# A change to a kernel

A Trainium2 kernel in Tile for eight cores. Each change is traced through the code before it is run; then its result is given, and at the end why.

## The reference

~~~python
import jax, jax.numpy as jnp
from jax import lax
import numpy as np
D_MODEL = 1024
BATCH = 1
SEQ = 256
DEPTH = 2
HEAD_DIM = 64
N_Q_HEADS = 8
N_KV_HEADS = 2
GQA_GROUP = N_Q_HEADS // N_KV_HEADS
ATTN_WIDTH = N_Q_HEADS * HEAD_DIM
KV_WIDTH = N_KV_HEADS * HEAD_DIM
WINDOW = 128
BLOCK = 128
CONV_WIDTH = D_MODEL - ATTN_WIDTH
CONV_KERNEL = 31
IN_PROJ_WIDTH = ATTN_WIDTH + 2 * KV_WIDTH + 2 * CONV_WIDTH
D_FF_DENSE = 2816
N_EXPERTS = 8
TOP_K = 2
D_FF_EXPERT = 3584
N_DENSE = (DEPTH + 1) // 2
N_MOE = DEPTH // 2
NORM_EPS = 1e-6
kernel_name = "hybrid_swa_sink_conformer_moe"
def rms_norm(x, g):
    xf = x.astype(jnp.float32)
    y = xf * lax.rsqrt(jnp.mean(xf * xf, axis=-1, keepdims=True) + NORM_EPS)
    return (y * g.astype(jnp.float32)).astype(x.dtype)
def layer_norm(x, g, b):
    xf = x.astype(jnp.float32)
    mu = jnp.mean(xf, axis=-1, keepdims=True)
    var = jnp.mean(jnp.square(xf - mu), axis=-1, keepdims=True)
    y = (xf - mu) * lax.rsqrt(var + NORM_EPS)
    return (y * g.astype(jnp.float32) + b.astype(jnp.float32)).astype(x.dtype)
def alibi_slopes():
    h = jnp.arange(1, N_Q_HEADS + 1, dtype=jnp.float32)
    return jnp.exp2(-8.0 * h / N_Q_HEADS)
def sliding_window_attention(q, k, v, sinks):
    B, S = q.shape[0], q.shape[1]
    nb = S // BLOCK
    qb = q.reshape(B, nb, BLOCK, N_KV_HEADS, GQA_GROUP, HEAD_DIM)
    def band(t):
        t = t.reshape(B, nb, BLOCK, N_KV_HEADS, HEAD_DIM)
        prev = jnp.pad(t, ((0, 0), (1, 0), (0, 0), (0, 0), (0, 0)))[:, :-1]
        return jnp.concatenate([prev, t], axis=2)
    kb, vb = band(k), band(v)
    scores = jnp.einsum('bnqkgd,bnskd->bnkgqs', qb, kb,
                        preferred_element_type=jnp.float32) * (HEAD_DIM ** -0.5)
    dist = (jnp.arange(BLOCK)[:, None] + BLOCK) - jnp.arange(2 * BLOCK)[None, :]
    valid = (dist >= 0) & (dist < WINDOW)
    first_blk_pad = (jnp.arange(nb)[:, None, None] == 0) & (jnp.arange(2 * BLOCK) < BLOCK)[None, None, :]
    valid = valid[None] & ~first_blk_pad
    slopes = alibi_slopes().reshape(N_KV_HEADS, GQA_GROUP)
    scores = scores - slopes[:, :, None, None] * dist.astype(jnp.float32)
    scores = jnp.where(valid[None, :, None, None], scores, -jnp.inf)
    sink = jnp.broadcast_to(sinks.astype(jnp.float32).reshape(N_KV_HEADS, GQA_GROUP, 1, 1),
                            scores.shape[:-1] + (1,))
    probs = jax.nn.softmax(jnp.concatenate([scores, sink], axis=-1), axis=-1)[..., :-1]
    out = jnp.einsum('bnkgqs,bnskd->bnqkgd', probs.astype(v.dtype), vb)
    return out.reshape(B, S, ATTN_WIDTH)
def conformer_conv(u, gate, w_dw, b_dw, ln_g, ln_b):
    h = u * jax.nn.sigmoid(gate)
    hp = jnp.pad(h, ((0, 0), (CONV_KERNEL - 1, 0), (0, 0)))
    h = lax.conv_general_dilated(hp, w_dw[:, None, :].astype(h.dtype), window_strides=(1,),
                                 padding='VALID', dimension_numbers=('NWC', 'WIO', 'NWC'),
                                 feature_group_count=CONV_WIDTH) + b_dw
    h = layer_norm(h, ln_g, ln_b)
    return jax.nn.silu(h)
def dense_swiglu(h, w_gate, w_up, w_down):
    return (jax.nn.silu(h @ w_gate) * (h @ w_up)) @ w_down
def moe_swiglu(h, w_router, w_gate, w_up, w_down):
    B, S, D = h.shape
    t = h.reshape(-1, D)
    logits = (t @ w_router).astype(jnp.float32)
    top_v, top_i = lax.top_k(logits, TOP_K)
    top_w = jax.nn.softmax(top_v, axis=-1)
    combine = jnp.sum(jax.nn.one_hot(top_i, N_EXPERTS, dtype=jnp.float32) * top_w[..., None], axis=1)
    out = jnp.zeros_like(t)
    for e in range(N_EXPERTS):
        y = (jax.nn.silu(t @ w_gate[e]) * (t @ w_up[e])) @ w_down[e]
        out = out + combine[:, e:e + 1].astype(t.dtype) * y
    return out.reshape(B, S, D)
def setup_float32(seed: int = 0) -> dict:
    key = jax.random.key(0)
    ks = jax.random.split(key, 24)
    f32 = jnp.float32
    nrm = lambda k, shape, scale: jax.random.normal(k, shape, f32) * scale
    return {
        "x": nrm(ks[0], (BATCH, SEQ, D_MODEL), 1.0),
        "attn_norm_g": 1.0 + nrm(ks[1], (DEPTH, D_MODEL), 0.02),
        "w_in": nrm(ks[2], (DEPTH, D_MODEL, IN_PROJ_WIDTH), D_MODEL ** -0.5),
        "q_norm_g": 1.0 + nrm(ks[3], (DEPTH, HEAD_DIM), 0.02),
        "k_norm_g": 1.0 + nrm(ks[4], (DEPTH, HEAD_DIM), 0.02),
        "sinks": nrm(ks[5], (DEPTH, N_Q_HEADS), 0.5),
        "conv_w": nrm(ks[6], (DEPTH, CONV_KERNEL, CONV_WIDTH), CONV_KERNEL ** -0.5),
        "conv_b": nrm(ks[7], (DEPTH, CONV_WIDTH), 0.02),
        "conv_ln_g": 1.0 + nrm(ks[8], (DEPTH, CONV_WIDTH), 0.02),
        "conv_ln_b": nrm(ks[9], (DEPTH, CONV_WIDTH), 0.02),
        "w_out": nrm(ks[10], (DEPTH, D_MODEL, D_MODEL), D_MODEL ** -0.5),
        "ffn_norm_g": 1.0 + nrm(ks[11], (DEPTH, D_MODEL), 0.02),
        "dense_w_gate": nrm(ks[12], (N_DENSE, D_MODEL, D_FF_DENSE), D_MODEL ** -0.5),
        "dense_w_up": nrm(ks[13], (N_DENSE, D_MODEL, D_FF_DENSE), D_MODEL ** -0.5),
        "dense_w_down": nrm(ks[14], (N_DENSE, D_FF_DENSE, D_MODEL), D_FF_DENSE ** -0.5),
        "w_router": nrm(ks[15], (N_MOE, D_MODEL, N_EXPERTS), D_MODEL ** -0.5),
        "moe_w_gate": nrm(ks[16], (N_MOE, N_EXPERTS, D_MODEL, D_FF_EXPERT), D_MODEL ** -0.5),
        "moe_w_up": nrm(ks[17], (N_MOE, N_EXPERTS, D_MODEL, D_FF_EXPERT), D_MODEL ** -0.5),
        "moe_w_down": nrm(ks[18], (N_MOE, N_EXPERTS, D_FF_EXPERT, D_MODEL), D_FF_EXPERT ** -0.5),
    }
def reference_float32(x, attn_norm_g, w_in, q_norm_g, k_norm_g, sinks, conv_w, conv_b, conv_ln_g,
              conv_ln_b, w_out, ffn_norm_g, dense_w_gate, dense_w_up, dense_w_down,
              w_router, moe_w_gate, moe_w_up, moe_w_down):
    B, S, _ = x.shape
    o_k = ATTN_WIDTH
    o_v = o_k + KV_WIDTH
    o_c = o_v + KV_WIDTH
    o_g = o_c + CONV_WIDTH
    for layer in range(DEPTH):
        h = rms_norm(x, attn_norm_g[layer])
        proj = h @ w_in[layer]
        q = proj[..., :o_k].reshape(B, S, N_Q_HEADS, HEAD_DIM)
        k = proj[..., o_k:o_v].reshape(B, S, N_KV_HEADS, HEAD_DIM)
        v = proj[..., o_v:o_c].reshape(B, S, N_KV_HEADS, HEAD_DIM)
        q = rms_norm(q, q_norm_g[layer])
        k = rms_norm(k, k_norm_g[layer])
        attn_out = sliding_window_attention(q, k, v, sinks[layer])
        conv_out = conformer_conv(proj[..., o_c:o_g], proj[..., o_g:], conv_w[layer],
                                  conv_b[layer], conv_ln_g[layer], conv_ln_b[layer])
        x = x + jnp.concatenate([attn_out, conv_out], axis=-1) @ w_out[layer]
        h = rms_norm(x, ffn_norm_g[layer])
        if layer % 2 == 0:
            i = layer // 2
            x = x + dense_swiglu(h, dense_w_gate[i], dense_w_up[i], dense_w_down[i])
        else:
            i = layer // 2
            x = x + moe_swiglu(h, w_router[i], moe_w_gate[i], moe_w_up[i], moe_w_down[i])
    return x
_drawn_inputs = setup_float32
def setup_float32(seed=0):
    import zlib
    import numpy as np
    out = dict(_drawn_inputs(seed))
    spreads = {}
    factors = {'q_norm_g': 3.058, 'k_norm_g': 5.324, 'sinks': 2.879}
    for name, (base, spread) in spreads.items():
        noise = np.random.default_rng([zlib.crc32(name.encode()), seed]).standard_normal(out[name].shape)
        drawn = base * np.exp(spread * noise) if base else spread * noise
        out[name] = __import__('jax').numpy.asarray(drawn.astype(out[name].dtype))
    for name, factor in factors.items():
        out[name] = (out[name] * factor).astype(out[name].dtype)
    return out
def setup_inputs():
    return {k: jnp.asarray(v).astype(jnp.bfloat16) for k, v in setup_float32(0).items()}
def reference(**inputs):
    out = reference_float32(**{k: v.astype(jnp.float32) for k, v in inputs.items()})
    return jax.tree.map(lambda v: v.astype(jnp.bfloat16), out)
~~~

## The kernel

This version passes the check below. Parts that the changes do not touch are left out, as marked.

~~~python
import numpy as np
from concourse import bass, mybir
F32 = mybir.dt.float32
F16 = mybir.dt.float16
BF16 = mybir.dt.bfloat16
U32 = mybir.dt.uint32
I32 = mybir.dt.int32
ACT = mybir.ActivationFunctionType
ALU = mybir.AluOpType
AX = mybir.AxisListType
ALL8 = ("core_a", "core_b", "hbm")
GROUPS = [list(range(8))]
P = 128
T = 256
KD = 8
FF = 352
FF_TILES = [(0, 128), (128, 128), (256, 96)]
NFE = 28
EPS = 1e-6
WINDOW = 4
WINDOW_LAST = 7
LAST_SPLIT = (0, 8, 16, 24, 28)
WARM_START = 8
WARM = 4
def input_shard_spec():
    return {
        "sinks": (None, ALL8),
        "conv_w": (None, None, ALL8),
# ... lines 29 to 38 left out
        "moe_w_down": (None, ALL8, None, None),
    }
def _bf16(a):
    import ml_dtypes
    return a.astype(ml_dtypes.bfloat16)
def _core_table():
    i = np.arange(128)[:, None].astype(np.float64)
    j1 = np.arange(256)[None, :]
    d1 = i + 128 - j1
    tab = np.zeros((8, 128, 258), np.float32)
    for h in range(8):
        s = 2.0 ** (-(h + 1))
        tab[h, :, 0:256] = np.where((d1 >= 0) & (d1 < 128), -s * d1, -1e30)
        tab[h, :, 256] = h
    return _bf16(tab)
def _const_table():
    c = np.zeros((128, 576), np.float32)
    c[:, 0:128] = np.eye(128)
    c[:, 128:192] = np.eye(128)[:, 0:64] + np.eye(128)[:, 64:128]
    c[:, 192:320] = np.triu(np.ones((128, 128)), 1)
    c[:, 320:576] = np.arange(256)[None, :]
    return _bf16(c)
def kernel(tc, ins, outs):
    nc = tc.nc
    out = outs[0]
    pid = nc.partition_id()
    core_tab = nc.inline_tensor(_core_table(), name="core_tab")
    const_tab = nc.inline_tensor(_const_table(), name="const_tab")
    kv = pid // 4
    lo, hi = slice(0, 64), slice(64, 128)
    with (
        tc.sbuf_pool(name="cst", bufs=1) as cp,
        tc.sbuf_pool(name="moew", bufs=1) as wp,
        tc.psum_pool(name="ps", bufs=7) as pp,
        tc.psum_pool(name="warm", bufs=1) as wpp,
    ):
        def psum(shape, dt=F32, name="ps"):
            return pp.tile(shape, dt, tag="ps", name=name)
        def ct(shape, dt, name):
            return cp.tile(shape, dt, name=name)
        ident = ct([P, P], F32, "ident")
        ident16 = ct([P, P], F16, "ident16")
        cst = ct([P, 192], BF16, "cst")
        cst2 = ct([P, 384], BF16, "cst2")
        identb = cst[:, 0:128]
        stacked = cst[:, 128:192]
        tri = cst2[:, 0:128]
        iota256 = cst2[:, 128:384]
        ones_b = ct([P, P], BF16, "ones_b")
        ones_f = ct([P, 1], F32, "ones_f")
        xT = ct([P, T], F32, "xT")
        xtail = ct([P, 2, P], F32, "xtail")
        scat = ct([P, 2, T], BF16, "scat")
        xe = ct([P, KD, T], BF16, "xe")
        wr = ct([P, KD, 8], BF16, "wr")
        half_neg = ct([P, 4], F32, "half_neg")
        pwarm = wpp.tile([P, 512], F32, name="pwarm")
        n_i = ct([1, 1], I32, "n_i")
        wgate = wp.tile([P, KD, 3584], BF16, name="wgate")
        wup = wp.tile([P, KD, 3584], BF16, name="wup")
        lp_cm = tc.sbuf_pool(name="layers", bufs=1, side="right")
        lp = lp_cm.__enter__()
        zp_cm = tc.sbuf_pool(name="layer0", bufs=1)
        zp = zp_cm.__enter__()
        def lt(shape, dt, name, tag=None):
            return lp.tile(shape, dt, name=name, tag=tag or name)
        def zt(shape, dt, name, tag=None):
            return zp.tile(shape, dt, name=name, tag=tag or name)
# ... lines 107 to 113 left out
        rows_c = lt([16, 128], BF16, "rows_c")
        rows_g = lt([8, 128], BF16, "rows_g")
        hs = lt([P, 288], F16, "hs")
        g1_16 = lt([P, 1], BF16, "g1_16")
        convb = lt([1, 2, 64], BF16, "convb")
        sink16 = lt([P, 2], BF16, "sink16")
        per_core = lt([P, 258], BF16, "per_core")
        engines = (
            mybir.EngineType.PE,
            mybir.EngineType.Activation,
            mybir.EngineType.DVE,
            mybir.EngineType.SP,
            mybir.EngineType.Pool,
        )
        order_cm = tc.manual_schedule(engines=set(engines))
        order_cm.__enter__()
        x_in = ins["x"][0].rearrange("(t p) d -> p t d", p=P)
        nc.vector.memset(rows_c[:], 0.0)
        nc.vector.memset(rows[:], 0.0)
        nc.gpsimd.memset(hs[:], 0.0)
        nc.sync.dma_start(out=xb[0][:], in_=x_in[:, 0, :])
        nc.scalar.dma_start(out=cst[:], in_=const_tab[:, 0:192])
        nc.scalar.dma_start(out=rows_g[:], in_=ins["attn_norm_g"][0].rearrange("(k p) -> k p", p=P))
        nc.sync.dma_start(out=xb[1][:], in_=x_in[:, 1, :])
        nc.vector.memset(ones_b[:], 1.0)
        nc.vector.memset(ones_f[:], 1.0)
        nc.vector.memset(half_neg[:], -0.5)
        act_ready = lt([1, 1], F32, "act_ready")
        nc.scalar.activation(act_ready[:], half_neg[0:1, 0:1], ACT.Exp)
        def load_conv_w(eng, l, dst, o):
            eng.dma_start(out=dst[o : o + 15, :], in_=ins["conv_w"][l, 0:30].rearrange("(i two) c -> i (two c)", two=2))
            eng.dma_start(out=dst[o + 15 : o + 16, 0:64], in_=ins["conv_w"][l, 30:31])
        load_conv_w(nc.scalar, 0, rows_c, 0)
        nc.gpsimd.dma_start(out=rows[11:13, 0:64], in_=ins["q_norm_g"][:, :])
        nc.gpsimd.dma_start(out=rows[13:15, 0:64], in_=ins["k_norm_g"][:, :])
        nc.gpsimd.dma_start(out=rows[15:17, 0:64], in_=ins["conv_ln_g"][:, :])
        nc.gpsimd.dma_start(out=rows[17:19, 0:64], in_=ins["conv_ln_b"][:, :])
        nc.gpsimd.dma_start(out=rows[9:11, :], in_=ins["ffn_norm_g"][:, :])
        load_conv_w(nc.gpsimd, 1, rows, 19)
        nc.gpsimd.dma_start(out=convb[:], in_=ins["conv_b"].rearrange("(o l) c -> o l c", o=1))
        with nc.allow_non_contiguous_dma(reason="small vectors"):
            nc.gpsimd.dma_start(out=sink16[:], in_=ins["sinks"].rearrange("l o -> o l").to_broadcast([P, 2]))
            nc.gpsimd.dma_start(
                out=g1_16[:], in_=ins["attn_norm_g"][1, bass.ds(pid * 128, 128)].rearrange("(p o) -> p o", o=1)
            )
        stream, queue = [], []
        data_dep = mybir.DependencyInfo(mybir.DependencyClass.Sync, mybir.DependencyReason.DATA)
        def feed(n, after=None, window=WINDOW):
            first = True
            while n > 0 and queue:
                dst, src, size = queue.pop(0)
# ... lines 165 to 167 left out
                for earlier, s in reversed(stream):
                    flying += s
                    if flying >= window:
                        tc.add_manual_dep(ld.ins, earlier.ins.name, data_dep, reason="bound the loads in flight")
                        break
                if first and after is not None:
                    tc.add_manual_dep(ld.ins, after.ins.name, data_dep, reason="leave the queues to the exchange")
                first = False
                stream.append((ld, size))
        def chunk(dst, src, size=1):
            queue.append((dst, src, size))
        def load_win(l, load):
            w = ins["w_in"][l].rearrange("(k p) c -> p k c", p=P)
            for c, src in (
                (0, pid * 64),
                (64, kv * 64 + 512),
                (128, kv * 64 + 640),
                (192, pid * 64 + 768),
                (256, pid * 64 + 1280),
            ):
                load(wmix[l][:, :, c : c + 64], w[:, :, bass.ds(src, 64)])
        def load_wo(l):
            chunk(wo[l][lo], ins["w_out"][l, 0:512].rearrange("(r p) c -> p r c", p=64))
            chunk(wo[l][hi], ins["w_out"][l, 512:1024].rearrange("(r p) c -> p r c", p=64))
        load_win(0, lambda dst, src: nc.sync.dma_start(out=dst, in_=src))
        chunk(cst2[:], const_tab[:, 192:576])
        chunk(per_core[:], core_tab[bass.ds(pid, 1)].rearrange("o p f -> (o p) f"))
        load_wo(0)
        for k in range(0, KD, 4):
            for w, nm in ((dwg, "dense_w_gate"), (dwu, "dense_w_up")):
                chunk(w[:, k : k + 4, :], ins[nm][0].rearrange("(k p) c -> p k c", p=P)[:, k : k + 4, :])
        feed(100)
        for i, (o, n) in enumerate(FF_TILES):
            chunk(dwd[0:n, i, :], ins["dense_w_down"][0, o : o + n])
        load_win(1, chunk)
        load_wo(1)
        wg_src = ins["moe_w_gate"][0, 0].rearrange("(k p) f -> p k f", p=P)
        wu_src = ins["moe_w_up"][0, 0].rearrange("(k p) f -> p k f", p=P)
        wd_src = ins["moe_w_down"][0, 0].rearrange("(k p) d -> p k d", p=P)
        for c in range(7):
            s = slice(c * 512, (c + 1) * 512)
            step = 2 if c < 4 else 4
            for w, src in ((wgate, wg_src), (wup, wu_src)):
                for k in range(0, KD, step):
                    chunk(w[:, k : k + step, s], src[:, k : k + step, s], step // 2)
        def warm(n):
            for _ in range(n):
                nc.tensor.matmul(
                    pwarm[:], lhsT=ones_b[:], rhs=ones_b[:].unsqueeze(1).to_broadcast([P, 4, P]), start=True, stop=True
                )
        def rsqrt(dst, src, n):
            nc.gpsimd.tensor_tensor(out=dst, in0=src, in1=half_neg[:, 0:n], op=ALU.pow)
        xg = [lt([P, KD, P], F16, f"xg{t}") for t in range(2)]
        vx = lt([P, 2], F32, "vx")
        rs = ct([P, 2], F32, "rs")
        rsh = lt([P, 2], F32, "rsh")
        warm(WARM_START)
        vec_g = lt([P, 8], F32, "vec_g")
        pvg = psum([P, 8], BF16)
        nc.tensor.transpose(pvg[:], rows_g[:], identb[0:8, 0:8])
        nc.vector.tensor_copy(ident[:], identb)
        nc.vector.tensor_copy(ident16[:], identb)
        nc.vector.tensor_copy(vec_g[:], pvg[:])
        ss0 = lt([P, 2], F32, "ss0")
        junk = zt([P, 1024], F32, "junk", "junk")
        def square(t):
            nc.scalar.activation(junk[:], xb[t][:], ACT.Square, accum_out=ss0[:, t : t + 1])
        square(0)
        vecs = lt([P, 35], F32, "vecs")
# ... lines 237 to 239 left out
        lnh = lt([64, 4], F32, "lnh")
        me = lt([P, 1], F32, "me")
        sink = lt([P, 2], F32, "sink")
        diag = [zt([P, 16, 64], BF16, "diag0"), lt([P, 16, 64], BF16, "diag1")]
        g_att1 = g_att1_t[:]
        g_ffn = [vecs[:, 9:10], vecs[:, 10:11]]
        def make_diag(l, taps, eng):
            eng.tensor_tensor(
                out=diag[l][:],
                in0=stacked.unsqueeze(1).to_broadcast([P, 16, 64]),
                in1=taps.unsqueeze(2).to_broadcast([P, 16, 64]),
                op=ALU.mult,
            )
# ... lines 253 to 262 left out
        pvc = psum([P, 16], BF16)
        nc.tensor.transpose(pvc[:], rows_c[:], identb[0:16, 0:16])
        nc.vector.tensor_copy(taps0[:], pvc[:])
        make_diag(0, taps0[:], nc.vector)
        def vectors():
            pvec = psum([P, 64], BF16)
            nc.tensor.transpose(pvec[:, 0:35], rows[:], identb[0:35, 0:35])
            nc.vector.tensor_copy(vecs[:], pvec[:, 0:35])
            nc.vector.scalar_tensor_tensor(
                out=gqk[:], in0=vecs[lo, 11:13], scalar=0.125, in1=vecs[lo, 13:15], op0=ALU.mult, op1=ALU.mult
            )
            nc.vector.tensor_scalar(lnh[lo, :], vecs[lo, 15:19], 0.5, None, op0=ALU.mult)
        def own_transpose():
            pt = psum([P, T], BF16)
            for t in range(2):
                nc.tensor.transpose(pt[:, t * P : (t + 1) * P], xb[t][:, bass.ds(pid * 128, 128)], identb)
            return pt
        def own_scales():
            nc.vector.tensor_copy(g_att1_t[:], g1_16[:])
            nc.vector.tensor_copy(me[:], per_core[:, 256:257])
        tsl = [slice(0, P), slice(P, 2 * P)]
        def first_stats():
            nc.vector.tensor_scalar(vx[:], ss0[:], 1.0 / 256, 4 * EPS, op0=ALU.mult, op1=ALU.add)
            rsqrt(rsh[:], vx[:], 2)
        def residual():
            pd = [psum([P, P]) for _ in range(2)]
            for t in range(2):
                nc.tensor.matmul(pd[t][:], lhsT=ident[:], rhs=xT[:, tsl[t]], start=True, stop=False)
            return pd
        def bcast(cc, dst, src, sem):
            return cc.remote_dma_broadcast_einops(dst, src, remote_sem=sem, repeat="R p f -> S p R f")
        def alltoall(cc, dst, src, sem):
            return cc.remote_dma_broadcast_einops(dst, src, remote_sem=sem, rearrange="R p S f -> S p R f")
        st_all = lt([P, KD, 2], F32, "st_all")
        def send_update(cc, sems, pd, accumulate, g, loads, first=None, pause=None, between=None, early_loads=False):
            st_own = lt([P, 2], F32, "st_own")
            sq = lt([P, T], F32, "xsq")
            incs = []
            pst = psum([P, 2])
            def square_sum(t):
                nc.tensor.matmul(pst[:, t : t + 1], lhsT=sq[:, tsl[t]], rhs=ones_f[:], start=True, stop=True)
# ... lines 304 to 327 left out
        def take_stats():
            nc.vector.tensor_reduce(out=vx[:], in_=st_all[:].rearrange("p r t -> p t r"), axis=AX.X, op=ALU.add)
            rsqrt(rsh[:], vx[:], 2)
        def take_scale():
            nc.vector.tensor_scalar(rs[:], rsh[:], 2.0, None, op0=ALU.mult)
        def project_in(l, t, width, c0):
            pp_t = psum([P, width])
            for k in range(KD):
                nc.tensor.matmul(
                    pp_t[:],
                    lhsT=xg[t][:, k, :],
                    rhs=wmix[l][:, k, c0 : c0 + width],
                    start=k == 0,
                    stop=k == KD - 1,
                )
            return pp_t
        def mixer(l, g_next, loads_stats, loads, first=None, begun=()):
# ... lines 345 to 380 left out
            for t in range(2):
# ... lines 382 to 390 left out
                for half in ph:
                    nc.tensor.transpose(half[:], ht[:].rearrange("p a c -> p (a c)"), ident16[:])
                nc.scalar.copy(hs[hi, 29 + t * P : 29 + (t + 1) * P], ph[1][hi, :])
                nc.vector.tensor_copy(hs[lo, 30 + t * P : 30 + (t + 1) * P], ph[0][lo, :])
            qT = lt([64, T], F32, "qT")
# ... lines 396 to 398 left out
            for t in range(2):
                nc.scalar.mul(v[:, t, :], pqkv[t][:, 128:192], rs[:, t : t + 1])
                qn = lt([P, 2, 64], F32, f"qn{t}")
                nc.vector.tensor_tensor(
                    out=qn[:],
                    in0=pqkv[t][:, 0:128].rearrange("p (a d) -> p a d", a=2),
                    in1=rq[:, t, :].unsqueeze(2).to_broadcast([P, 2, 64]),
                    op=ALU.mult,
                )
                qns.append(qn)
            if l == 0:
                pt_own = own_transpose()
                vectors()
                nc.vector.tensor_copy(sink[:], sink16[:])
            cv, pcs, pqt = [], [], []
            cst_own = lt([P, 12], F32, "cst_own")
            cst_all = lt([P, KD, 12], F32, "cst_all")
            for t in range(2):
                pc = psum([P, 64])
                for i in range(16):
                    nc.tensor.matmul(
# ... lines 420 to 422 left out
                        start=i == 0,
                        stop=False,
                    )
                nc.tensor.matmul(pc[:], lhsT=ones_b[0:1, :], rhs=convb[:, l, :], start=False, stop=True)
                pcs.append(pc)
                stats = nc.vector.bn_stats(cst_own[:, 6 * t : 6 * t + 6], pc[:])
# ... lines 429 to 433 left out
            for t in range(2):
                pq = psum([P, P])
                nc.tensor.transpose(pq[:], qns[t][:].rearrange("p a d -> p (a d)"), ident[:])
                pqt.append(pq)
            nc.vector.tensor_scalar(qT[:, tsl[0]], pqt[0][lo, :], gqk[:, l : l + 1], None, op0=ALU.mult)
            nc.scalar.copy(kT[:, tsl[1]], pqt[1][hi, :])
            nc.scalar.copy(kT[:, tsl[0]], pqt[0][hi, :])
            nc.vector.tensor_scalar(qT[:, tsl[1]], pqt[1][lo, :], gqk[:, l : l + 1], None, op0=ALU.mult)
            if l == 0:
                nc.vector.tensor_copy(xT[:], pt_own[:])
            with tc.collective(replica_groups=GROUPS, shared_outs=[cst_all[:]], sems=1) as cc:
                (s0,) = cc.sems
                i0 = cc.remote_dma_broadcast_einops(cst_all[:], cst_own[:], remote_sem=s0, repeat="R p f -> S p R f")
                cc.wait_inc(s0, i0, acquire=[cst_all[:]])
            feed(loads_stats, stats_ready)
            spans = (slice(0, 128), slice(128, 384))
            psc = [psum([P, 128]), psum([P, 256])]
            for t in range(2):
                nc.tensor.matmul(psc[t][:], lhsT=identb, rhs=per_core[:, 128 - 128 * t : 256], start=True, stop=False)
            nc.tensor.matmul(psc[0][:], lhsT=qT[:, 0:128], rhs=kT[:, 0:128], start=False, stop=True)
            nc.tensor.matmul(psc[1][:], lhsT=qT[:, 128:256], rhs=kT[:], start=False, stop=True)
            warm(3)
            mx = lt([P, 2], F32, "mx")
            nm = lt([P, 2], F32, "nm")
            sm = lt([P, 2], F32, "sm")
# ... lines 459 to 465 left out
            for t in range(2):
                u = slice(t, t + 1)
                nc.vector.tensor_reduce(out=mx[:, u], in_=psc[t][:], axis=AX.X, op=ALU.max)
                nc.vector.tensor_scalar(nm[:, u], mx[:, u], sink[:, l : l + 1], -1.0, op0=ALU.max, op1=ALU.mult)
                nc.scalar.activation(pr[:, spans[t]], psc[t][:], ACT.Exp, bias=nm[:, u], accum_out=sm[:, u])
                nc.scalar.activation(se[:, u], nm[:, u], ACT.Exp, bias=sink[:, l : l + 1])
            for t in range(2):
# ... lines 473 to 476 left out
            def transpose_probs(t):
                ppt = psum([P, 128 + 128 * t], F16)
                for i in range(1 + t):
                    o = (t + i) * P
                    nc.tensor.transpose(ppt[:, i * P : (i + 1) * P], pr[:, o : o + P], ident16[:])
                if t == 0:
                    nc.vector.tensor_copy(pT[:, spans[t]], ppt[:])
                else:
                    nc.scalar.copy(pT[:, spans[t]], ppt[:])
            def weigh(t):
                for i in range(1 + t):
                    o = (t + i) * P
                    nc.tensor.matmul(po[t][:], lhsT=pT[:, o : o + P], rhs=v[:, i, :], start=i == 0, stop=i == t)
            def total_probs(t):
                u = slice(t, t + 1)
                nc.vector.tensor_tensor(out=sm[:, u], in0=sm[:, u], in1=se[:, u], op=ALU.add)
                nc.vector.reciprocal(sm[:, u], sm[:, u])
# ... lines 494 to 499 left out
            def attn_out(t):
                nc.vector.tensor_scalar(pre[t][:, 0:64], po[t][:], sm[:, t : t + 1], None, op0=ALU.mult)
                nc.tensor.transpose(pat[:, tsl[t]], pre[t][:, 0:64], ident16[:])
            def conv_norm(t):
                nc.vector.tensor_scalar(
                    pre[t][:, 64:128], cv[t][:], mv[:, t, 0:1], cr[:, t : t + 1], op0=ALU.subtract, op1=ALU.mult
                )
            def conv_out(t):
                for half in pcv:
                    nc.tensor.transpose(half[:, tsl[t]], pre[t][:, 64:128], ident16[:])
                nc.scalar.activation(
                    ct2[t][lo, :], pcv[0][:, tsl[t]], ACT.Tanh, scale=lnh[lo, l : l + 1], bias=lnh[lo, 2 + l : 3 + l]
                )
                nc.vector.tensor_scalar(
                    cy[t][lo, :], pcv[1][:, tsl[t]], lnh[lo, l : l + 1], lnh[lo, 2 + l : 3 + l], op0=ALU.mult, op1=ALU.add
                )
            def attn_copy(t):
                nc.scalar.copy(cat_own[t][lo, :], pat[:, tsl[t]])
            def gate(t):
                return nc.vector.scalar_tensor_tensor(
                    out=cat_own[t][hi, :], in0=ct2[t][lo, :], scalar=1.0, in1=cy[t][lo, :], op0=ALU.add, op1=ALU.mult
                )
# ... lines 522 to 550 left out
                def project(t):
                    for r in range(KD):
                        nc.tensor.matmul(pd[t][:], lhsT=wo[l][:, r, :], rhs=cat[t][:, r, :], start=False, stop=r == KD - 1)
# ... lines 554 to 565 left out
        def dense_up(t):
            pg, pu = psum([P, FF]), psum([P, FF])
            for dst, w in ((pg, dwg), (pu, dwu)):
                for k in range(KD):
                    nc.tensor.matmul(dst[:], lhsT=xg[t][:, k, :], rhs=w[:, k, :], start=k == 0, stop=k == KD - 1)
            tg = zt([P, FF], F32, f"tg{t}")
            hm = zt([P, FF], F16, f"hm{t}")
            nc.scalar.activation(tg[:], pg[:], ACT.Tanh, scale=rsh[:, t : t + 1])
            nc.vector.scalar_tensor_tensor(out=tg[:], in0=tg[:], scalar=1.0, in1=pg[:], op0=ALU.add, op1=ALU.mult)
            nc.vector.scalar_tensor_tensor(
                out=hm[:], in0=tg[:], scalar=rs2[:, t : t + 1], in1=pu[:], op0=ALU.mult, op1=ALU.mult
            )
            return hm
        def dense_transpose(t, hm):
            pht = [psum([P, 2, P], F16), psum([96, P], F16)]
            for i, (o, n) in enumerate(FF_TILES):
                dst = pht[0][:, i, :] if i < 2 else pht[1][:]
                nc.tensor.transpose(dst, hm[:, o : o + n], ident16[:])
            nc.scalar.copy(hT[:, 0:2, tsl[t]], pht[0][:])
            nc.vector.tensor_copy(hT[0:96, 2, tsl[t]], pht[1][:])
        def dense_down(t, m):
            py = psum([P, 4, P])
            for j in range(4):
                for i, (o, n) in enumerate(FF_TILES):
                    nc.tensor.matmul(
                        py[:, j, :],
                        lhsT=dwd[0:n, i, (m + j) * P : (m + j + 1) * P],
                        rhs=hT[0:n, i, tsl[t]],
                        start=i == 0,
                        stop=i == 2,
                    )
            return py
        def keep_part(t, m, py):
            if m == 0:
                return nc.vector.tensor_copy(part[t][:, m : m + 4, :], py[:])
            return nc.scalar.copy(part[t][:, m : m + 4, :], py[:])
        make_diag(1, vecs[:, 19:35], nc.gpsimd)
        hm0 = dense_up(0)
        hm1 = dense_up(1)
        with tc.collective(
            replica_groups=GROUPS, shared_outs=[z[:] for z in (*recv, *xg, st_all)], sems=5
        ) as cc:
            sems = cc.sems
            dense_transpose(0, hm0)
# ... lines 610 to 621 left out
            def total(t):
                for c in range(KD):
                    nc.tensor.matmul(pd[t][:], lhsT=ident16[:], rhs=recv[t][:, c, :], start=False, stop=c == KD - 1)
            def router_weights():
                pwr = psum([P, 8, KD], BF16)
                for e in range(8):
                    nc.tensor.transpose(pwr[:, e, :], wr8[:].rearrange("k (p e) -> k e p", e=8)[:, e, :], identb[0:8, 0:8])
                nc.vector.tensor_copy(wr[:], pwr[:].rearrange("p e k -> p k e"))
                warm(3)
# ... lines 631 to 635 left out
        zp_cm.__exit__(None, None, None)
        la_cm = tc.sbuf_pool(name="late_a", bufs=1, reuse_waits="tile")
        la = la_cm.__enter__()
        wdown_a = la.tile([P, NFE, 512], BF16, name="wdown_a")
# ... lines 640 to 649 left out
        def route():
# ... lines 651 to 659 left out
            for t in range(2):
                for c in range(2):
# ... lines 662 to 664 left out
                    pxs.append(px)
            nc.vector.tensor_scalar(sel[:], mi[:, :, 0:2], me[:], None, op0=ALU.is_equal)
            nc.vector.tensor_tensor(out=mask[:], in0=sel[:, :, 0], in1=sel[:, :, 1], op=ALU.add)
            nc.vector.tensor_copy(mask16[:], mask[:])
            take_scale()
        mixer(1, g_ffn[1], 8, 100, route, begun)
        route()
        xtok = [lt([P, 1024], F16, f"xtok{t}", f"cat{t}") for t in range(2)]
        ppos = psum([P, 3])
        for t in range(2):
            nc.tensor.matmul(ppos[0:1, 2:3], lhsT=mask16[:, t : t + 1], rhs=ones_b[:, 0:1], start=t == 0, stop=t == 1)
        nc.tensor.matmul(ppos[:, 0:1], lhsT=tri, rhs=mask16[:, 0:1], start=True, stop=True)
        nc.tensor.matmul(ppos[:, 1:2], lhsT=tri, rhs=mask16[:, 1:2], start=True, stop=False)
        nc.tensor.matmul(ppos[:, 1:2], lhsT=ones_b[:], rhs=mask16[:, 0:1], start=False, stop=True)
        warm(4)
        nc.vector.tensor_scalar(n_i[:], ppos[0:1, 2:3], 1.0, None, op0=ALU.max)
        pos = ct([P, 2], F32, "pos")
        nc.vector.tensor_copy(pos[:], ppos[:, 0:2])
        smat = lt([P, 2, T], BF16, "smat")
        wmat = ct([P, 2, T], BF16, "wmat")
        for t in range(2):
            nc.vector.tensor_scalar(
                smat[:, t, :], iota256, pos[:, t : t + 1], mask[:, t : t + 1], op0=ALU.is_equal, op1=ALU.mult
            )
        for i, px in enumerate(pxs):
            t, c = i // 2, i % 2
            if i % 2 == 0:
                nc.scalar.mul(xtok[t][:, c * 512 : (c + 1) * 512], px[:], rs[:, t : t + 1])
            else:
                nc.vector.tensor_scalar(
                    xtok[t][:, c * 512 : (c + 1) * 512], px[:], rs[:, t : t + 1], None, op0=ALU.mult
                )
        def extent(eng):
            reg = eng.shape_register(0)
            eng.move_shape([reg], [[(1, eng.value_load(n_i[0:1, 0:1], min_val=1, max_val=T))]])
            return reg
        n_pe, n_act, n_dve = extent(nc.tensor), extent(nc.scalar), extent(nc.vector)
        for k in range(KD):
            pe = psum([P, T])
            for t in range(2):
                nc.tensor.matmul(
                    pe[:].shape_from_register(n_pe),
                    lhsT=xtok[t][:, k * P : (k + 1) * P],
                    rhs=smat[:, t, :].shape_from_register(n_pe),
                    start=t == 0,
                    stop=t == 1,
                )
            if k % 2 == 0:
                nc.vector.tensor_copy(xe[:, k, :].shape_from_register(n_dve), pe[:].shape_from_register(n_dve))
            else:
                nc.scalar.activation(xe[:, k, :].shape_from_register(n_act), pe[:].shape_from_register(n_act), ACT.Copy)
        dl = ct([P, 2], F32, "dl")
        def combine_weights():
            w01 = ct([P, 2, 2], F32, "w01")
            comb = ct([P, 2], F32, "comb")
            nc.vector.tensor_scalar(w01[:, :, 0], dl[:], 1.0, None, op0=ALU.add)
            nc.vector.reciprocal(w01[:, :, 0], w01[:, :, 0])
            nc.vector.tensor_tensor(out=w01[:, :, 1], in0=dl[:], in1=w01[:, :, 0], op=ALU.mult)
            nc.vector.tensor_tensor(out=w01[:], in0=w01[:], in1=sel[:], op=ALU.mult)
            nc.vector.tensor_reduce(out=comb[:], in_=w01[:], axis=AX.X, op=ALU.add)
            for t in range(2):
                nc.vector.tensor_scalar(
                    wmat[:, t, :], iota256, pos[:, t : t + 1], comb[:, t : t + 1], op0=ALU.is_equal, op1=ALU.mult
                )
        def combine_transposes():
            pxt = psum([P, 2, P])
            for t in range(2):
                nc.tensor.transpose(pxt[:, t, :], xT[:, t * P : (t + 1) * P], ident[:])
            nc.vector.tensor_copy(xtail[:], pxt[:])
            for s in range(2):
                pw = psum([P, T], BF16)
                for t in range(2):
                    nc.tensor.transpose(pw[:, t * P : (t + 1) * P], wmat[:, t, s * P : (s + 1) * P], identb)
                nc.vector.tensor_copy(scat[:, s, :], pw[:])
# ... lines 739 to 745 left out
        with tc.sbuf_pool(name="late", bufs=1, side="right", reuse_waits="tile") as mp:
            parts = [mp.tile([P, KD, P], BF16, name=f"part1{t}") for t in range(2)]
            recvs = [mp.tile([P, KD, P], BF16, name=f"recv1{t}") for t in range(2)]
            wdown_b = mp.tile([P, NFE, 512], BF16, name="wdown_b")
            for c in range(2):
                s = slice(c * 256, (c + 1) * 256)
                for k0, k1 in zip(LAST_SPLIT[:-1], LAST_SPLIT[1:]):
                    chunk(
                        wdown_b[:, k0:k1, s], wd_src[:, k0:k1, 512 + c * 256 : 512 + (c + 1) * 256], 2
                    )
            feed(100, window=WINDOW_LAST)
            hid = mp.tile([P, NFE, T], BF16, name="hid")
            sls = [mp.tile([P, T], F32, name=f"sl{i}") for i in range(2)]
            uls = [mp.tile([P, T], F32, name=f"ul{i}") for i in range(2)]
            yTs = [mp.tile([P, T], BF16, name=f"yT{i}") for i in range(2)]
            for i in range(2):
                nc.gpsimd.memset(sls[i][:], 0.0)
                nc.gpsimd.memset(uls[i][:], 0.0)
                nc.gpsimd.memset(yTs[i][:], 0.0)
            for f in range(NFE):
                if f == 5:
                    combine_weights()
                if f == 12:
                    combine_transposes()
                pg = psum([P, 2, T])
                for j, w in enumerate((wgate, wup)):
                    for k in range(KD):
                        nc.tensor.matmul(
                            pg[:, j, :].shape_from_register(n_pe),
                            lhsT=w[:, k, f * P : (f + 1) * P],
                            rhs=xe[:, k, :].shape_from_register(n_pe),
                            start=k == 0,
                            stop=k == KD - 1,
                        )
                sl = sls[f % 2]
                nc.scalar.activation(
                    sl[:].shape_from_register(n_act), pg[:, 0, :].shape_from_register(n_act), ACT.Silu
                )
                ul = uls[f % 2]
                nc.vector.tensor_copy(ul[:].shape_from_register(n_dve), pg[:, 1, :].shape_from_register(n_dve))
                nc.vector.tensor_tensor(out=hid[:, f, :], in0=sl[:], in1=ul[:], op=ALU.mult)
            def scatter(m, py):
                yT = yTs[m % 2]
                late = m == KD - 1
                if late:
                    nc.scalar.activation(yT[:].shape_from_register(n_act), py[:].shape_from_register(n_act), ACT.Copy)
                else:
                    nc.vector.tensor_copy(yT[:].shape_from_register(n_dve), py[:].shape_from_register(n_dve))
                yield
                pyt = psum([P, 2, P], BF16)
                for s in range(2):
                    nc.tensor.transpose(pyt[:, s, :], yT[:, s * P : (s + 1) * P], identb)
                yt = mp.tile([P, 2, P], BF16, name=f"yt{m % 2}", tag=f"yt{m % 2}")
                if late:
                    nc.vector.tensor_copy(yt[:], pyt[:])
                else:
                    nc.scalar.copy(yt[:], pyt[:])
                yield
                pz = [psum([P, P]) for _ in range(2)]
                for t in range(2):
                    for s in range(2):
                        nc.tensor.matmul(
                            pz[t][:], lhsT=scat[:, s, tsl[t]], rhs=yt[:, s, :], start=s == 0, stop=s == 1
                        )
                nc.vector.tensor_copy(parts[0][:, m, :], pz[0][:])
                nc.scalar.copy(parts[1][:, m, :], pz[1][:])
                yield
            def down(py, m, f):
                wd = wdown_a if m < 4 else wdown_b
                nc.tensor.matmul(
                    py[:].shape_from_register(n_pe),
                    lhsT=wd[:, f, m % 4 * P : (m % 4 + 1) * P],
                    rhs=hid[:, f, :].shape_from_register(n_pe),
                    start=f == 0,
                    stop=f == NFE - 1,
                )
# ... lines 822 to 844 left out
            fin = mp.tile([P, 2, P], BF16, name="fin")
# ... lines 846 to 869 left out
~~~

## The check

Each version is built for the chip and then run in the instruction-level simulator with its race detector on. The run must end, and the outputs must be finite and agree with the reference within bounds. A version can fail by a data race, a semaphore race, a deadlock, NaN or inf, wrong values, a read of memory that it has not written, or a refusal by the build. The simulator fills memory that was never written with NaN and refuses most reads of bytes that still belong to an earlier tile. Tile gives a tile its slot at its first write; tiles of one tag take their slots in the order in which the code first writes them, while other ready work may be reordered; a deadlock over slots is found when the kernel is built.

## Change 1, to the kernel above

~~~diff
--- before.py
+++ after.py
@@ -42,28 +42,16 @@
     import ml_dtypes
     return a.astype(ml_dtypes.bfloat16)
 def _core_table():
-    i = np.arange(128)[:, None].astype(np.float64)
-    j1 = np.arange(256)[None, :]
-    d1 = i + 128 - j1
-    tab = np.zeros((8, 128, 258), np.float32)
+    tab = np.zeros((8, 128, 2), np.float32)
     for h in range(8):
-        s = 2.0 ** (-(h + 1))
-        tab[h, :, 0:256] = np.where((d1 >= 0) & (d1 < 128), -s * d1, -1e30)
-        tab[h, :, 256] = h
-    return _bf16(tab)
-def _const_table():
-    c = np.zeros((128, 576), np.float32)
-    c[:, 0:128] = np.eye(128)
-    c[:, 128:192] = np.eye(128)[:, 0:64] + np.eye(128)[:, 64:128]
-    c[:, 192:320] = np.triu(np.ones((128, 128)), 1)
-    c[:, 320:576] = np.arange(256)[None, :]
-    return _bf16(c)
+        tab[h, :, 0] = 2.0 ** (-(h + 1))
+        tab[h, :, 1] = h
+    return tab
 def kernel(tc, ins, outs):
     nc = tc.nc
     out = outs[0]
     pid = nc.partition_id()
     core_tab = nc.inline_tensor(_core_table(), name="core_tab")
-    const_tab = nc.inline_tensor(_const_table(), name="const_tab")
     kv = pid // 4
     lo, hi = slice(0, 64), slice(64, 128)
     with (
@@ -93,7 +81,7 @@
         wr = ct([P, KD, 8], BF16, "wr")
         half_neg = ct([P, 4], F32, "half_neg")
         pwarm = wpp.tile([P, 512], F32, name="pwarm")
-        n_i = ct([1, 1], I32, "n_i")
+        n_i = ct([1, 2], I32, "n_i")
         wgate = wp.tile([P, KD, 3584], BF16, name="wgate")
         wup = wp.tile([P, KD, 3584], BF16, name="wup")
         lp_cm = tc.sbuf_pool(name="layers", bufs=1, side="right")
@@ -117,7 +105,9 @@
         g1_16 = lt([P, 1], BF16, "g1_16")
         convb = lt([1, 2, 64], BF16, "convb")
         sink16 = lt([P, 2], BF16, "sink16")
-        per_core = lt([P, 258], BF16, "per_core")
+        per_core = lt([P, 2], F32, "per_core")
+        band = lt([P, 256], BF16, "band")
+        bias = lt([P, 256], BF16, "bias")
         engines = (
             mybir.EngineType.PE,
             mybir.EngineType.Activation,
@@ -130,9 +120,12 @@
         x_in = ins["x"][0].rearrange("(t p) d -> p t d", p=P)
         nc.vector.memset(rows_c[:], 0.0)
         nc.vector.memset(rows[:], 0.0)
+        nc.gpsimd.memset(identb, 0.0)
+        nc.gpsimd.affine_select(
+            out=identb, in_=identb, pattern=[[-1, 128]], compare_op=ALU.not_equal, fill=1.0, base=0, channel_multiplier=1
+        )
         nc.gpsimd.memset(hs[:], 0.0)
         nc.sync.dma_start(out=xb[0][:], in_=x_in[:, 0, :])
-        nc.scalar.dma_start(out=cst[:], in_=const_tab[:, 0:192])
         nc.scalar.dma_start(out=rows_g[:], in_=ins["attn_norm_g"][0].rearrange("(k p) -> k p", p=P))
         nc.sync.dma_start(out=xb[1][:], in_=x_in[:, 1, :])
         nc.vector.memset(ones_b[:], 1.0)
@@ -155,6 +148,13 @@
             nc.gpsimd.dma_start(out=sink16[:], in_=ins["sinks"].rearrange("l o -> o l").to_broadcast([P, 2]))
             nc.gpsimd.dma_start(
                 out=g1_16[:], in_=ins["attn_norm_g"][1, bass.ds(pid * 128, 128)].rearrange("(p o) -> p o", o=1)
+            )
+        nc.gpsimd.iota(
+            band[:], pattern=[[1, 256]], base=-128, channel_multiplier=-1, allow_small_or_imprecise_dtypes=True
+        )
+        for pattern, base, cm, op in (([[-1, 256]], 128, 1, ALU.is_ge), ([[1, 256]], 0, -1, ALU.is_gt)):
+            nc.gpsimd.affine_select(
+                out=band[:], in_=band[:], pattern=pattern, compare_op=op, fill=-1e30, base=base, channel_multiplier=cm
             )
         stream, queue = [], []
         data_dep = mybir.DependencyInfo(mybir.DependencyClass.Sync, mybir.DependencyReason.DATA)
@@ -190,8 +190,7 @@
             chunk(wo[l][lo], ins["w_out"][l, 0:512].rearrange("(r p) c -> p r c", p=64))
             chunk(wo[l][hi], ins["w_out"][l, 512:1024].rearrange("(r p) c -> p r c", p=64))
         load_win(0, lambda dst, src: nc.sync.dma_start(out=dst, in_=src))
-        chunk(cst2[:], const_tab[:, 192:576])
-        chunk(per_core[:], core_tab[bass.ds(pid, 1)].rearrange("o p f -> (o p) f"))
+        chunk(per_core[:], core_tab[bass.ds(pid, 1)].rearrange("o p f -> (o p) f"), 0)
         load_wo(0)
         for k in range(0, KD, 4):
             for w, nm in ((dwg, "dense_w_gate"), (dwu, "dense_w_up")):
@@ -227,6 +226,7 @@
         nc.tensor.transpose(pvg[:], rows_g[:], identb[0:8, 0:8])
         nc.vector.tensor_copy(ident[:], identb)
         nc.vector.tensor_copy(ident16[:], identb)
+        nc.vector.tensor_tensor(out=stacked, in0=identb[:, 0:64], in1=identb[:, 64:128], op=ALU.add)
         nc.vector.tensor_copy(vec_g[:], pvg[:])
         ss0 = lt([P, 2], F32, "ss0")
         junk = zt([P, 1024], F32, "junk", "junk")
@@ -279,7 +279,7 @@
             return pt
         def own_scales():
             nc.vector.tensor_copy(g_att1_t[:], g1_16[:])
-            nc.vector.tensor_copy(me[:], per_core[:, 256:257])
+            nc.vector.tensor_copy(me[:], per_core[:, 1:2])
         tsl = [slice(0, P), slice(P, 2 * P)]
         def first_stats():
             nc.vector.tensor_scalar(vx[:], ss0[:], 1.0 / 256, 4 * EPS, op0=ALU.mult, op1=ALU.add)
@@ -407,6 +407,7 @@
                 )
                 qns.append(qn)
             if l == 0:
+                nc.vector.tensor_scalar(bias[:], band[:], per_core[:, 0:1], None, op0=ALU.mult)
                 pt_own = own_transpose()
                 vectors()
                 nc.vector.tensor_copy(sink[:], sink16[:])
@@ -449,7 +450,7 @@
             spans = (slice(0, 128), slice(128, 384))
             psc = [psum([P, 128]), psum([P, 256])]
             for t in range(2):
-                nc.tensor.matmul(psc[t][:], lhsT=identb, rhs=per_core[:, 128 - 128 * t : 256], start=True, stop=False)
+                nc.tensor.matmul(psc[t][:], lhsT=identb, rhs=bias[:, 128 - 128 * t : 256], start=True, stop=False)
             nc.tensor.matmul(psc[0][:], lhsT=qT[:, 0:128], rhs=kT[:, 0:128], start=False, stop=True)
             nc.tensor.matmul(psc[1][:], lhsT=qT[:, 128:256], rhs=kT[:], start=False, stop=True)
             warm(3)
@@ -600,6 +601,12 @@
                 return nc.vector.tensor_copy(part[t][:, m : m + 4, :], py[:])
             return nc.scalar.copy(part[t][:, m : m + 4, :], py[:])
         make_diag(1, vecs[:, 19:35], nc.gpsimd)
+        nc.gpsimd.affine_select(
+            out=tri, in_=ones_b[:], pattern=[[1, 128]], compare_op=ALU.is_gt, fill=0.0, base=0, channel_multiplier=-1
+        )
+        nc.gpsimd.iota(
+            iota256, pattern=[[1, 256]], base=0, channel_multiplier=0, allow_small_or_imprecise_dtypes=True
+        )
         hm0 = dense_up(0)
         hm1 = dense_up(1)
         with tc.collective(
@@ -677,9 +684,11 @@
         nc.tensor.matmul(ppos[:, 1:2], lhsT=tri, rhs=mask16[:, 1:2], start=True, stop=False)
         nc.tensor.matmul(ppos[:, 1:2], lhsT=ones_b[:], rhs=mask16[:, 0:1], start=False, stop=True)
         warm(4)
-        nc.vector.tensor_scalar(n_i[:], ppos[0:1, 2:3], 1.0, None, op0=ALU.max)
+        nc.vector.tensor_scalar(n_i[:, 0:1], ppos[0:1, 2:3], 1.0, None, op0=ALU.max)
         pos = ct([P, 2], F32, "pos")
         nc.vector.tensor_copy(pos[:], ppos[:, 0:2])
+        over = ct([1, 1], F32, "over")
+        nc.vector.tensor_scalar(over[:], ppos[0:1, 2:3], 128.5, 127.0, op0=ALU.is_gt, op1=ALU.mult)
         smat = lt([P, 2, T], BF16, "smat")
         wmat = ct([P, 2, T], BF16, "wmat")
         for t in range(2):
@@ -694,9 +703,9 @@
                 nc.vector.tensor_scalar(
                     xtok[t][:, c * 512 : (c + 1) * 512], px[:], rs[:, t : t + 1], None, op0=ALU.mult
                 )
-        def extent(eng):
+        def extent(eng, i=0, most=T):
             reg = eng.shape_register(0)
-            eng.move_shape([reg], [[(1, eng.value_load(n_i[0:1, 0:1], min_val=1, max_val=T))]])
+            eng.move_shape([reg], [[(1, eng.value_load(n_i[0:1, i : i + 1], min_val=1, max_val=most))]])
             return reg
         n_pe, n_act, n_dve = extent(nc.tensor), extent(nc.scalar), extent(nc.vector)
         for k in range(KD):
@@ -714,6 +723,7 @@
             else:
                 nc.scalar.activation(xe[:, k, :].shape_from_register(n_act), pe[:].shape_from_register(n_act), ACT.Copy)
         dl = ct([P, 2], F32, "dl")
+        nc.vector.tensor_scalar(n_i[:, 1:2], over[:], 1.0, None, op0=ALU.add)
         def combine_weights():
             w01 = ct([P, 2, 2], F32, "w01")
             comb = ct([P, 2], F32, "comb")
@@ -758,7 +768,9 @@
             sls = [mp.tile([P, T], F32, name=f"sl{i}") for i in range(2)]
             uls = [mp.tile([P, T], F32, name=f"ul{i}") for i in range(2)]
             yTs = [mp.tile([P, T], BF16, name=f"yT{i}") for i in range(2)]
+            yts = [mp.tile([P, 2, P], BF16, name=f"yt{i}") for i in range(2)]
             for i in range(2):
+                nc.gpsimd.memset(yts[i][:], 0.0)
                 nc.gpsimd.memset(sls[i][:], 0.0)
                 nc.gpsimd.memset(uls[i][:], 0.0)
                 nc.gpsimd.memset(yTs[i][:], 0.0)
@@ -767,6 +779,8 @@
                     combine_weights()
                 if f == 12:
                     combine_transposes()
+                if f == 16:
+                    m_pe, m_act, m_dve = (extent(eng, 1, P) for eng in (nc.tensor, nc.scalar, nc.vector))
                 pg = psum([P, 2, T])
                 for j, w in enumerate((wgate, wup)):
                     for k in range(KD):
@@ -793,20 +807,35 @@
                     nc.vector.tensor_copy(yT[:].shape_from_register(n_dve), py[:].shape_from_register(n_dve))
                 yield
                 pyt = psum([P, 2, P], BF16)
-                for s in range(2):
-                    nc.tensor.transpose(pyt[:, s, :], yT[:, s * P : (s + 1) * P], identb)
-                yt = mp.tile([P, 2, P], BF16, name=f"yt{m % 2}", tag=f"yt{m % 2}")
+                nc.tensor.transpose(pyt[:, 0, :], yT[:, 0:P], identb)
+                nc.tensor.matmul(
+                    pyt[:, 1, :].shape_from_register(m_pe),
+                    lhsT=yT[:, P:T],
+                    rhs=identb.shape_from_register(m_pe),
+                    is_transpose=True,
+                )
+                yt = yts[m % 2]
                 if late:
-                    nc.vector.tensor_copy(yt[:], pyt[:])
+                    nc.vector.tensor_copy(yt[:, 0, :], pyt[:, 0, :])
+                    nc.vector.tensor_copy(
+                        yt[:, 1, :].shape_from_register(m_dve), pyt[:, 1, :].shape_from_register(m_dve)
+                    )
                 else:
-                    nc.scalar.copy(yt[:], pyt[:])
+                    nc.scalar.copy(yt[:, 0, :], pyt[:, 0, :])
+                    nc.scalar.activation(
+                        yt[:, 1, :].shape_from_register(m_act), pyt[:, 1, :].shape_from_register(m_act), ACT.Copy
+                    )
                 yield
                 pz = [psum([P, P]) for _ in range(2)]
                 for t in range(2):
-                    for s in range(2):
-                        nc.tensor.matmul(
-                            pz[t][:], lhsT=scat[:, s, tsl[t]], rhs=yt[:, s, :], start=s == 0, stop=s == 1
-                        )
+                    nc.tensor.matmul(pz[t][:], lhsT=scat[:, 0, tsl[t]], rhs=yt[:, 0, :], start=True, stop=False)
+                    nc.tensor.matmul(
+                        pz[t][:].shape_from_register(m_pe),
+                        lhsT=scat[:, 1, tsl[t]],
+                        rhs=yt[:, 1, :].shape_from_register(m_pe),
+                        start=False,
+                        stop=True,
+                    )
                 nc.vector.tensor_copy(parts[0][:, m, :], pz[0][:])
                 nc.scalar.copy(parts[1][:, m, :], pz[1][:])
                 yield
~~~

### Trace

1. The hunks in order.
 - Tables: `core_tab` becomes float32 `[8,128,2]` (slope, core index); `const_tab` goes.
 - `n_i` grows to `[1,2]`; `per_core` becomes `[P,2]` F32; `band` and `bias` are new, `[P,256]` BF16.
 - GpSimd builds `identb`; its load goes.
 - GpSimd builds `band` with one iota and two selects.
 - The `cst2` load goes; the `per_core` load gets size 0.
 - VectorE builds `stacked`; `me` reads column 1; `bias` is built at l = 0 and feeds the score matmul.
 - GpSimd builds `tri` and `iota256` after `make_diag(1, ...)`.
 - `over`, `n_i[:, 1:2]`, a parameterised `extent`, and `m_pe/m_act/m_dve` at f = 16.
 - `yts` preallocated and zeroed; in `scatter` the second half is bounded by m.

2. `identb`: memset 0, then the select keeps the input where p - j != 0 and fills 1.0 where p = j. That is the identity. Could the select read stale zeros on the Q7 cores? The Trainium skill's GPSIMD page says consecutive Pool instructions are no barrier between cores, but each core owns its own 16 partitions, and both instructions cover the same partitions 0-127. Tile's dependency tracking also covers the pair. The readers `transpose(pvg...)`, `ident` and `ident16` come later and use the same tile.

3. `stacked` = `identb[:, 0:64] + identb[:, 64:128]`: column j has ones at p = j and p = 64 + j, as the old table had. The writes go to columns 128-191, the reads come from 0-127, so nothing overlaps in place. Both inputs start at partition 0, so the quadrant hazard does not arise. Its first printed reader, `make_diag(0, ...)`, comes later on VectorE.

4. `band`: iota gives -128 + j - i = -(i + 128 - j) = -d1. Range: i = 0, j = 0 gives -128; i = 127, j = 0 gives -255; i = 0, j = 255 gives 127. Every integer up to 256 is exact in bf16. The first select keeps 128 + i - j >= 0, so d1 >= 0. The second keeps j - i > 0, so d1 < 128. The rest becomes -1e30. That is the old mask.

5. `bias = band * per_core[:, 0:1]`: slopes are 2^-1 to 2^-8, so -d1*s is exact in bf16. Does the mask survive the multiplication? -1e30/256 is about -3.9e27, and its exponential is still 0. The max over a row sees the diagonal, which is always valid, so neither infinity nor NaN arises. An F32 `[P,1]` scalar against bf16 data is allowed. `bias` is written once at l = 0 and still lives in `lp` at l = 1.

6. `per_core` load: source `[1,128,2]` float32, viewed as `[128,2]`, last dim contiguous, dtypes equal, so no cast. The size 0 enters `flying += s`, which adds nothing to the window. Part of `feed` is left out, so how `n` falls is not judged. Both consumers (`bias`, `me`) read the tile and are ordered behind the load by Tile.

7. `tri`: keep `ones_b` where j - p > 0, else 0: strictly upper triangular, as `np.triu(..., 1)`. `iota256`: 0 to 255 on every partition, exact. Both fill `cst2`, whose printed readers are the `ppos` matmuls after `route()` and the later `smat` and `wmat`. The two writes stand earlier, before the dense block, so `cst2` is fully written.

8. `over`: a count of 64 gives 0; 128 gives 128 > 128.5 false, 0; 129 gives 127. `n_i[:, 1]` is then 1 or 128, within `min_val=1, max_val=128`. `ppos` is read by `over` on VectorE just after `pos`, so its slot is released without waiting on any later tile. `n_i[:, 1:2]` is written before the f loop, and its reads stand at f = 16, so a value is there.

9. Do the second `extent` calls overwrite the first registers? Both calls use `eng.shape_register(0)`, each binding a fresh handle. If the argument named a physical register, `n_pe` would become 1 from f = 16 on, leaving most of `hid` wrong. The code passes 0 although an index `i` stands beside it in `extent`, and no printed line calls the argument an index. The Trainium skill does not say. This remains the main uncertainty, not a shown fault.

10. `pyt[:, 1, :]`: the skill page on TensorE gives out = in.T @ identity, so `yT[:, P:T]` is lhsT and `identb` is moving. Output partitions are tokens 128-255 and columns are model columns. Bounding the columns by m = 1 does not select tokens. Is that wrong? m = 1 only when the count is at most 128. Then `yT` columns from n up to 255 still hold the initial memset zeros, because every evacuation writes only the first n columns. The second half contributes zero, so dropping 127 columns changes nothing. At m = 128 it is the full transpose.

11. Odd transposed count: the PSUM page of the Trainium skill says a 2-byte transpose writes words, and an odd count zeroes the following half-word. With m = 1, `pyt[:, 1, 0]` starts at byte 256, word aligned, and the zero lands in column 1 of the same half. No instruction reads that column at m = 1. The transpose clears bits, not the data of half 0.

12. Reads of `pyt`: half 0 is read over 128 written columns, half 1 over m columns, with `m_act` or `m_dve` equal to `m_pe`. Both transposes stand before both copies. Could ScalarE read half 0 while PE writes half 1 in the same bank? Tile serializes same-bank pairs of two engines within a tensor, and the copy is traced after both.

13. `pz[t]`: the first matmul writes all 128 columns with start; the second adds onto columns 0 to m-1, whose bits are set. At m = 1 it adds `scat[:, 1]` times `yt[:, 1, 0:1]`, which is zero and finite on all 128 partitions. The `parts` copies read only columns the first matmul wrote. bf16 operands meet an F32 output, as required.

14. `yts`: formerly one slot per tag `yt0`, `yt1` with bufs = 1, now two fixed tiles of the same size. Reuse at m + 2 waits on the PE reads through Tile's WAR tracking. PE reads for m need only evacuations from m, so no cycle forms. GpSimd memsets precede the first ScalarE or VectorE write, and that overlap is tracked. `m_pe` is bound at f = 16 of 28; the lines that drive `scatter` are left out, so its first call is not judged.

15. Space: `lp` grows by about 0.5 KiB and `cp` by one small tile; the total cannot be formed.

16. Weighing: the masks, identities and tables equal the old ones bit for bit where it matters, and the bounded second half drops only zeros. The riskiest new access is the read of `pyt[:, 1, :]` with m columns; the transpose with the same count closes it, together with the zeroed tail of `yT`. The residual risks are the shape register argument and builder acceptance of the dynamic transpose. The forecast is a pass.

Verdict before the run: it passes the check (chance of passing: 71 in 100).

### Result

The version gave wrong values.

~~~text
AssertionError: relative error 2.646455e-01 > 2e-2
assert 0.2646454912629634 < 0.02
~~~

## Trying a fix

The run ended with finite output; the relative error, 0.2646, exceeds the bound 2e-2. Likely, `eng.shape_register(0)` names the engine's physical register 0. Then the change's second calls, `extent(eng, 1, P)` at f = 16, overwrite what `n_pe`, `n_act` and `n_dve` refer to. With at most 128 tokens, `n_i[:, 1:2]` is 1. From f = 16 on, the gate and up matmuls, `down` and the `yT` evacuation cover one column, so nearly every routed token loses its expert output while `yT`'s zeros stay. A missing expert sum in an otherwise intact residual stream suits this error. The repair must keep both extents live per engine. Indexing the register by `i` in `extent` does so at the shared point; no other printed line names a register.

~~~diff
--- before.py
+++ after.py
@@ -705,5 +705,5 @@
                 )
         def extent(eng, i=0, most=T):
-            reg = eng.shape_register(0)
+            reg = eng.shape_register(i)
             eng.move_shape([reg], [[(1, eng.value_load(n_i[0:1, i : i + 1], min_val=1, max_val=most))]])
             return reg
~~~

The first three calls keep register 0 and the second three use register 1, so moving the extent of 1 or 128 no longer changes the token count that later instructions read. No tile or space changes. The risk is that the argument is not an index, or that another use holds register 1; a second fault in the generated tables or the bounded transpose could also be hidden. The size and finiteness of the error favour a pass. Chance of passing: 84 in 100.

The patched version passed the check.

The pass confirms that index `i` keeps both extents live, and so bears out the reading of the argument as an index; the version was not run on a chip. The patch cures the fault and gives up no part of the change. "No other printed line names a register" is too wide: `move_shape([reg], ...)` and each `shape_from_register` use one; the true fact is that no other printed line calls `shape_register`.

## Why change 1 failed

The rule is that `shape_register` takes an index on its engine: asking twice for one index gives one register. It comes from the passing run, which changes only that argument. Before the change each of the three engines called `extent` once in the printed lines, so nothing there rewrote register 0. A chip would run the same shortened extents and give wrong values too (not run).

The trace in hindsight. Step 9 found the place and then passed it. It quoted `eng.shape_register(0)` and described the failure, yet assumed "each binding a fresh handle" without a line for it. Its argument ran backwards: an `i` standing beside a constant 0, in a function newly given that `i`, is the mark of an index left unparameterised. The original code called it once per engine, so that call could not show freshness, while the change makes two live extents per engine. Its "leaving most of `hid` wrong" overcounts: f = 16 to 27 are 12 of the 28 blocks of `hid`, and the shortened `down` and `yT` evacuation lose the remaining columns whatever `hid` holds.

Step 10 leaned on that: "every evacuation writes only the first n columns" takes the extent to be n, but `n_dve` and `n_act` then hold the value of m. Its conclusion that the columns past n are zero still holds; what it missed is the loss of columns below n. Step 16 ranked the read of `pyt[:, 1, :]` as riskiest and treated the register as a residual risk. The arithmetic of the mask, band and selects recounts correctly.

To carry over. When a helper that takes a register by a constant index is called a second time on the same engine while the first value is still used, check that the two calls name different registers before reading any of the extents.
